# A change to a kernel

A Trainium2 kernel in Tile. Each change is traced through the code before it is run; then its result is given, and at the end why.

## The inputs

From the reference program:

~~~python
D_MODEL = 1024
BATCH = 1
SEQ = 512
DEPTH = 2
DEC_BATCH = 1
DEC_SEQ = 64
PAST_LEN = 512
CHUNK = 64
Q_BLOCK = 128
N_AB_LAYERS = (DEPTH + 1) // 2
N_SB_LAYERS = DEPTH // 2
N_SUB = 3
DN_HEADS = 8
DN_DK = 64
DN_DV = 64
DN_WIDTH = DN_HEADS * DN_DK
DN_CONV = 4
SC_WIDTH = D_MODEL // 2
SC_CONV = 3
AB_PROJ = 3 * DN_WIDTH + DN_HEADS * DN_DV + 2 * DN_HEADS + 3 * SC_WIDTH
AB_OUT = DN_HEADS * DN_DV + SC_WIDTH
SB_HEADS = 16
SB_DH = D_MODEL // SB_HEADS
SB_WIDTH = SB_HEADS * SB_DH
D_FF = 2816
NORM_EPS = 1e-6
kernel_name = 'hybrid_gdn_shortconv_stickbreak_stream_step'
~~~

The reference program's inputs, by name, type and shape:

~~~text
x_prompt: float32 [1, 512, 1024]
x_sample: float32 [1, 64, 1024]
c_prompt: float32 [1, 1024]
c_sample: float32 [1, 1024]
state_delta: float32 [1, 1, 8, 64, 64]
state_qkv_conv: float32 [1, 1, 3, 1536]
state_sconv: float32 [1, 1, 2, 512]
cache_k: float32 [1, 1, 16, 512, 64]
cache_v: float32 [1, 1, 16, 512, 64]
norm_g: float32 [2, 3, 1024]
ada_w: float32 [2, 1024, 9216]
ada_b: float32 [2, 9216]
ff_w_in: float32 [2, 2, 1024, 5632]
ff_w_out: float32 [2, 2, 2816, 1024]
ab_w_in: float32 [1, 1024, 3600]
ab_conv_qkv: float32 [1, 4, 1536]
dn_A_log: float32 [1, 8]
dn_dt_bias: float32 [1, 8]
dn_norm_g: float32 [1, 64]
sc_conv: float32 [1, 3, 512]
ab_w_out: float32 [1, 1024, 1024]
sb_w_qkv: float32 [1, 1024, 3072]
sb_w_out: float32 [1, 1024, 1024]
final_g: float32 [1024]
~~~

## The kernel

This version passes the check below. Parts that the changes do not touch are left out, as marked.

~~~python
from contextlib import ExitStack
import concourse.bass as bass
import concourse.tile as tile
from concourse import mybir
from concourse._compat import with_exitstack
import concourse._compat as _compat
def _warn_once_fixed(msg, *args, **kwargs):
    kwargs.pop("level", None)
    pass
_compat.warn_once_per_call_stack = _warn_once_fixed
_compat.log.warn_once_per_call_stack = _warn_once_fixed
try:
    import concourse.bass as _b
    _b.log.warn_once_per_call_stack = _warn_once_fixed
except Exception:
    pass
F32 = mybir.dt.float32
F32R = mybir.dt.float32r
BF = mybir.dt.bfloat16
I32 = mybir.dt.int32
AF = mybir.ActivationFunctionType
OP = mybir.AluOpType
AX = mybir.AxisListType
P = 128
NT = 576
NPR = 512
HALF = ((0, 288), (288, 576))
GROUPS = (((0, 288, 0),), ((288, 512, 0), (512, 576, 1)))
D = 1024
FF = 2816
CHUNKS = ((0, 8), (8, 8), (16, 6))
EPS = 1e-6
FIRST = "f0 00 f1 01 f2 s 02 f3 t 10 03 11 12 f4 13 04 14 f5 05 15 f6 06 16 f7 07 17"
RAW = 582
CV = 579
SOFF = 515
SEM = 200.0
SLACK = 500.0
LOV = ((),())
PK = ((1,5),(0,1))
LOLAG = 0
DSH = ((2, 4, 6), (1, 4, 6))
def plan():
    out = []
    def two(tiles):
        n = max(1, len(tiles) // 2)
        out.append([tiles[:n], tiles[n:]] if len(tiles) > 1 else [tiles])
    def ffn(f):
        for j0, nj in CHUNKS:
            for j in range(j0, j0 + nj):
                two([("in", f, tuple(range(8)), j * P), ("in", f, tuple(range(8)), FF + j * P)])
            ks = tuple(range(j0, j0 + nj))
            for ms in outs(nj):
                two([("out", f, ks, m * P) for m in ms])
    k8 = tuple(range(8))
    ffn(0)
    col = {"ab": "ab"}
    for i in range(4):
        col[f"q{i}"] = i * P
        col[f"k{i}"] = 512 + i * P
        col[f"v{i}"] = 1024 + i * P
        col[f"z{i}"] = 1536 + i * P
        col[f"B{i}"] = 2064 + i * P
        col[f"C{i}"] = 2576 + i * P
        col[f"x{i}"] = 3088 + i * P
    for pr in MIX0:
        two([("ab", 0, k8, col[n]) for n in pr])
    for ks in ABO:
        for ms in outs(len(ks)):
            two([("abo", 0, ks, m * P) for m in ms])
    ffn(1)
    ffn(2)
    for pr in MIX1:
        two([("sb", 0, k8, {"q": 0, "k": 1024, "v": 2048}[n[0]] + int(n[1:]) * P) for n in pr])
    for ks in SBO:
        for ms in outs(len(ks)):
            two([("sbo", 0, ks, m * P) for m in ms])
    ffn(3)
    return out
_m0 = ("ab k0 q0 v0 z0 C0 k1 x0 q1 v1 z1 z2 k2 q2 B0 C1 v2 x1 k3 C2 q3 v3 z3 x2 B1 C3 x3 B2 B3").split()
MIX0 = [tuple(_m0[i:i + 2]) for i in range(0, len(_m0), 2)]
_m1 = [f"{c}{i}" for i in range(8) for c in "qkv"]
MIX1 = [(_m1[i], _m1[i + 1]) for i in range(0, 24, 2)]
SBO = ((0, 1, 2, 3, 4), (5, 6, 7))
ABO = ((4, 5, 6, 7), (0, 1, 2, 3))
def blocks(gr):
    return sum(len(t[2]) for t in gr)
def outs(nk):
    n = 2 if nk > 4 else (4 if nk > 2 else 8)
    return [tuple(range(m, m + n)) for m in range(0, 8, n)]
class Model:
    def __init__(self):
        self.t = {"PE": 0.0, "DVE": 0.0, "ACT": 0.0, "POOL": 0.0, "SP": 0.0, "DMA": 0.0}
        self.w, self.r, self.base, self.ring = {}, {}, {}, {}
        self.table = None
    @staticmethod
    def region(ap):
        v = ap.ap
        if str(ap.space) == bass.MemoryType.DRAM:
            return 0, 1 << 40, 0, 1
        p, lo = divmod(ap.offset, v[0][0])
        return lo, lo + sum(abs(s) * (n - 1) for s, n in v[1:]) + 1, p, p + v[0][1]
    @staticmethod
    def size(ap):
        n = 1
        for _, c in ap.ap[1:]:
            n *= c
        return n
    def _end(self, table, ap, eng=None):
        lo, hi, p, q = self.region(ap)
        return max((e if eng is None else e + (130.0 if eng == f else SEM) for a, b, c, d, f, e in
                    table.get(ap.tensor.name, ()) if a < hi and lo < b and c < q and p < d), default=0.0)
    def ready(self, *aps):
        return max(self._end(self.w, ap) for ap in aps)
    def alloc(self, key, bufs, name):
        ring = self.ring.setdefault(key, [])
        if len(ring) >= bufs:
            old = ring.pop(0)
            ends = [row[-1] for t in (self.w, self.r) for row in t.pop(old, ())]
            self.base[name] = max(ends, default=0.0)
        ring.append(name)
    def free(self, key, bufs):
        ring = self.ring.get(key, [])
        if len(ring) < bufs:
            return 0.0
        return max((row[-1] for t in (self.w, self.r) for row in t.get(ring[0], ())), default=0.0)
    def issue(self, eng, outs, ins, cost):
        start = self.t[eng]
        for ap in ins:
            start = max(start, self._end(self.w, ap, eng))
            if str(ap.space) == bass.MemoryType.PSUM:
                ends = [row[-1] + SEM for row in self.r.get(ap.tensor.name, ()) if row[4] != eng]
                start = max([start] + ends)
        for ap in outs:
            start = max(start, self._end(self.w, ap), self._end(self.r, ap), self.base.get(ap.tensor.name, 0.0))
        end = start + cost
        self.t[eng] = end
        self.mark(outs, ins, end, eng)
        return end
    def mark(self, outs, ins, end, eng):
        for table, aps in ((self.w, outs), (self.r, ins)):
            for ap in aps:
                lo, hi, p, q = self.region(ap)
                rows = table.setdefault(ap.tensor.name, [])
                rows[:] = [x for x in rows if not (lo <= x[0] and x[1] <= hi and p <= x[2] and x[3] <= q)]
                rows.append((lo, hi, p, q, eng, end))
class Eng:
    def __init__(self, model, name, eng):
        self.m, self.name, self.eng = model, name, eng
    def __getattr__(self, op):
        real = getattr(self.eng, op)
        def call(*args, **kw):
            r = real(*args, **kw)
            aps = [x for x in args if hasattr(x, "tensor")]
            out = kw.get("out", aps[0])
            ins = aps[0 if "out" in kw else 1:] + [x for k, x in kw.items() if k not in ("out", "accum_out") and hasattr(x, "tensor")]
            outs = [out] + ([kw["accum_out"]] if "accum_out" in kw else [])
            if op == "activation" and args[2] not in (AF.Copy, AF.Identity, AF.Square, self.m.table):
                self.m.table = args[2]
                self.m.t["ACT"] += 1283.0
            self.m.issue(self.name, outs, ins, self.cost(op, out, ins))
            return r
        return call
    def cost(self, op, out, ins):
        n = Model.size(out)
        ps = any(str(x.space) == bass.MemoryType.PSUM for x in ins + [out])
        if self.name == "PE":
            if op == "transpose":
                return 107.0
            if ins[0].dtype == F32:
                return max(27.0, n * 1.667)
            return max(107.0, n * 0.417 + 3.0)
        if self.name == "ACT":
            return n * 0.833 + (51.0 if ps else 95.0)
        if self.name == "POOL":
            if op == "tensor_tensor" or op in ("tensor_mul", "tensor_add", "tensor_sub"):
                return n * 2.1 + 90.0
            return n * 1.0 + 90.0
        f = 130.0 if any(Model.size(x) == 1 for x in ins) and n > 1 else 65.0
        if op == "tensor_reduce":
            n = Model.size(ins[0])
        if op == "reciprocal":
            return n * 6.25 + 65.0
        if op in ("tensor_scalar", "tensor_copy", "memset") and not ps:
            return n * 0.52 + f
        return n * 1.04 + f
class Ring:
    def __init__(self, model, pool, bufs=1):
        self.m, self.pool, self.bufs = model, pool, bufs
    def tile(self, shape, dt, name, bufs=None):
        kw = {"bufs": bufs} if bufs else {}
        t = self.pool.tile(shape, dt, name=name, **kw)
        self.m.alloc((id(self), name), bufs or self.bufs, t.tensor.name)
        return t
    def free(self, name, bufs=None):
        return self.m.free((id(self), name), bufs or self.bufs)
class Sched:
    def __init__(self, model, room):
        self.m, self.room = model, room
        self.tasks = []
        self.running = False
    @property
    def clock(self):
        return self.m.t["PE"]
    def spawn(self, gen, at=0.0, low=False):
        t = [at, gen, False, low]
        self.tasks.append(t)
        self.tasks.sort(key=lambda v: v[3])
        return t
    def _step(self, t):
        self.running = True
        try:
            t[0] = next(t[1])
        except StopIteration:
            t[2] = True
            self.tasks.remove(t)
        self.running = False
    def tick(self):
        if self.running:
            return
        while True:
            due = [t for t in self.tasks if t[0] <= self.clock]
            if not due or self.room() > self.clock:
                return
            self._step(due[0])
    def finish(self, t):
        self.until(lambda: t[2])
    def until(self, done):
        while not done():
            u = min(self.tasks, key=lambda v: v[0])
            self.m.t["PE"] = max(self.clock, u[0], self.room())
            self._step(u)
@with_exitstack
def encoder_step(ctx: ExitStack, tc: tile.TileContext, a, o):
    nc = tc.nc
    M = Model()
# ... lines 237 to 243 left out
    base = Ring(M, ctx.enter_context(tc.tile_pool(name="base", bufs=1)), 1)
    wst = Ring(M, ctx.enter_context(tc.tile_pool(name="wst", bufs=3)), 3)
    wsp = Ring(M, ctx.enter_context(tc.tile_pool(name="wsp", bufs=4)), 4)
    psum = Ring(M, ctx.enter_context(tc.tile_pool(name="psum", bufs=4, space=bass.MemoryType.PSUM)), 4)
    S = Sched(M, lambda: psum.free("a"))
    dram = Ring(M, ctx.enter_context(tc.tile_pool(name="dram", bufs=2, space=bass.MemoryType.DRAM)), 2)
    ctx.enter_context(tc.manual_schedule())
    V, A, G, T = (Eng(M, n, e) for n, e in (("DVE", nc.vector), ("ACT", nc.scalar), ("POOL", nc.gpsimd),
                                            ("PE", nc.tensor)))
    def dma(out, in_, eng="SP"):
        (nc.sync if eng == "SP" else nc.scalar).dma_start(out, in_)
        outs, ins = ([x] if hasattr(x.tensor, "bufs") else [] for x in (out, in_))
        ap = (outs or ins)[0]
        start = M.issue(eng, outs, ins, 60.0)
        M.t["DMA"] = max(M.t["DMA"], start + 1300.0) + 4.0 * ap.ap[0][1] * Model.size(ap) / 300.0
        M.mark(outs, ins, M.t["DMA"] + 700.0, eng)
    NSM = a["small"].shape[1]
    x = base.tile([P, 8, NT], F32, name="x")
    small = base.tile([P, NSM], F32, name="small")
    cm = base.tile([P, 6, P], F32, name="cm")
    XH = base.tile([P, 8, NT], F32R, name="XH")
    XL = base.tile([P, 8, NT], F32R, name="XL")
    mod = base.tile([P, 2, 9, 8, 2], F32, name="mod")
    ones = base.tile([P, P], F32, name="ones")
# ... lines 268 to 288 left out
    def w_dma():
        if nxt[0] < len(grans):
            i, g = grans[nxt[0]]
            nxt[0] += 1
            n = blocks(pairs[i][g]) * P
            t = wst.tile([P, 1024], F32, name="stage")
            st[i, g] = t
            dma(t[:, :n], bass.AP(tensor=a["w"].tensor, offset=a["w"].offset + offs[i, g],
                                                ap=[[n, P], [1, n]]))
    def w_prep(i, g, E=None):
        if i >= len(pairs) or g >= len(pairs[i]):
            return
        h, l = wsp.tile([P, 1024], F32R, name="wh"), wsp.tile([P, 1024], F32R, name="wl")
        wt.setdefault(i, []).append((h, l))
        s = st.pop((i, g))
        n = blocks(pairs[i][g]) * P
        A.activation(h[:, :n], s[:, :n], AF.Copy)
        E = E or G if E or share[0] and M.t["POOL"] + 1.1 * n < M.t["DVE"] else V
        E.tensor_sub(l[:, :n], s[:, :n], h[:, :n].bitcast(F32))
        if not paused[0]:
            w_dma()
    pos = [0]
    def dense(evacs, ks=None, inter=False, mid=None):
# ... lines 312 to 315 left out
        for half, (t0, t1) in enumerate(HALF):
            if half == 1 and mid:
                mid()
            for q in range(n):
# ... lines 320 to 331 left out
                def mm(g, k):
# ... lines 333 to 337 left out
                    H, L = (XH, XL) if ks is None else SRC
                    if f:
                        ps[g] = psum.tile([P, 288], F32, name="d")
# ... lines 341 to 357 left out
    def dense_first(evacs, feed):
        pos[0] = 2
        ps = {}
        def mm(q, kt):
            for half, (t0, t1) in enumerate(HALF):
                for g in range(2):
                    wh, wl = wt[q][g]
                    c = kt * P
                    if (q, g, half) not in ps:
                        ps[q, g, half] = psum.tile([P, 288], F32, name="da"[q])
                    T.matmul(ps[q, g, half], wh[:, c:c + P], XH[:, kt, t0:t1], start=kt == 0, stop=False)
                    T.matmul(ps[q, g, half], wh[:, c:c + P], XL[:, kt, t0:t1], start=False, stop=False)
                    T.matmul(ps[q, g, half], wl[:, c:c + P], XH[:, kt, t0:t1], start=False, stop=kt == 7)
        for step in FIRST.split():
            if step[0] == "f":
                feed(int(step[1]))
# ... lines 374 to 389 left out
    SRC = [None, None]
    def rsqrt(v, y, t):
        V.tensor_scalar(y.bitcast(I32), v.bitcast(I32), -0.5, float(0x5F1FFFF9), op0=OP.mult, op1=OP.add)
        d = 3.17e-7
        for c1, c2 in ((0.703952253 * 2.38924456, -0.703952253), (1.5 * (1 + d), -0.5 * (1 + d))):
            V.tensor_mul(t, y, y)
            V.scalar_tensor_tensor(t, t, c2, v, op0=OP.mult, op1=OP.mult)
            V.scalar_tensor_tensor(y, t, c1, y, op0=OP.add, op1=OP.mult)
    acc = {}
    def stats(pool, m, half, E=G):
        t0, t1 = HALF[half]
        if m == 0:
            acc[half] = pool.tile([P, 288], F32, name=f"acc{half}")
            A.activation(acc[half], x[:, 0, t0:t1], AF.Square)
            return
        q = pool.tile([P, 288], F32, name="sq", bufs=2)
        A.activation(q, x[:, m, t0:t1], AF.Square)
        if m < 7:
            E.tensor_add(acc[half], acc[half], q)
        else:
            acc["last", half] = q
    def norm_r(pool, halves):
        n = 3 * len(halves)
        ps = psum.tile([P, 6], F32, name="a")[:96, :n]
        for j in range(n):
            half, js = halves[j // 3], slice(96 * (j % 3), 96 * (j % 3) + 96)
            T.matmul(ps[:, j:j + 1], acc[half][:, js], ones[:, 0:1], start=True, stop=False)
            T.matmul(ps[:, j:j + 1], acc["last", half][:, js], ones[:, 0:1], start=False, stop=True)
        v, t, r = (pool.tile([P, 6], F32, name=m, bufs=2)[:96, :n] for m in ("nv", "nt", "nr"))
        V.tensor_scalar(v, ps, 1.0 / D, EPS, op0=OP.mult, op1=OP.add)
        rsqrt(v, r, t)
        return r
    def spread(r):
        pb = psum.tile([P, 3, 96], F32, name="a")
        for j in range(3):
            T.matmul(pb[:, j], r[:, j:j + 1].to_broadcast([96, P]), ident[:96, :96], start=True, stop=True)
        return pb.rearrange("p j t -> p (j t)")
    def norm(pool, half, out):
        r = norm_r(pool, [half])
        yield M.ready(r)
        r = spread(r)
        late = []
        for kt in range(8):
            late.append(out(kt, half, r))
            if kt >= LOLAG:
                late.pop(0)()
            yield S.clock + 800.0
        for f in late:
            f()
    def modulated(pool, l, s, dsh=DSH):
        def out(kt, half, r):
            t0 = HALF[half][0]
            u = pool.tile([P, 288], F32, name="hf", bufs=5)
# ... lines 443 to 453 left out
            E = V if kt in LOV[half] else G
            return lambda: E.tensor_sub(XL[:, kt, t0:t0 + 288], u, XH[:, kt, t0:t0 + 288].bitcast(F32))
        return out
    def split(src, ks):
        for t0, t1 in HALF:
            for i in ks:
                A.activation(XH[:, i, t0:t1], src[:, i, t0:t1], AF.Copy)
                V.tensor_sub(XL[:, i, t0:t1], src[:, i, t0:t1], XH[:, i, t0:t1].bitcast(F32))
    def residual(l, s, m, half, ps):
        t0 = HALF[half][0]
        for c0, c1, g in GROUPS[half]:
            V.scalar_tensor_tensor(x[:, m, c0:c1], ps[:, c0 - t0:c1 - t0], mod[:, l, s * 3 + 2, m, g:g + 1],
                                   x[:, m, c0:c1], op0=OP.mult, op1=OP.add)
    aw = {}
    def ada_dma(pool, todo):
        if todo:
            l, n = todo.pop(0)
            aw[l, n] = pool.tile([P, D], F32, name="aw", bufs=3)
            dma(aw[l, n], a["ada"][l, n])
    def ada_tile(pool, cb, l, j, kt):
        w = aw.pop((l, j * 8 + kt))
        for g in range(2):
            jk = pool.tile([P, D], BF, name="jk")
            V.scalar_tensor_tensor(jk, w, 1.0, cb[:, g, :], op0=OP.mult, op1=OP.mult,
                                   accum_out=mod[:, l, j, kt, g:g + 1])
    def ada_end(l, j, k0=0, n=8):
        m = mod[:, l, j, k0:k0 + n]
        b = sm["ada_b"][:, l, j * 8 + k0:j * 8 + k0 + n].unsqueeze(2).to_broadcast([P, n, 2])
        V.tensor_add(m, m, b)
        s, kind = divmod(j, 3)
        if kind == 1:
            gn = sm["norm_g"][:, l * 3 + s, k0:k0 + n].unsqueeze(2).to_broadcast([P, n, 2])
            V.scalar_tensor_tensor(m, m, 1.0, gn, op0=OP.add, op1=OP.mult)
        if kind == 2 and s != 1:
            V.tensor_scalar(m, m, 0.5, None, op0=OP.mult)
# ... lines 489 to 502 left out
    def ada_cond(pool):
        cb = pool.tile([P, 2, D], F32, name="cb")
        dma(cb, bass.AP(tensor=a["c"].tensor, offset=a["c"].offset, ap=[[0, P], [D, 2], [1, D]]))
        A.activation(cb, cb, AF.Silu)
        return cb
    def last_pairs(pool, l, s, ks, out):
        task = {}
        def mk(ms):
            def evac(g, half, ps):
                residual(l, s, ms[g], half, ps)
                stats(pool, ms[g], half)
                if ms[g] == 7:
                    task[half] = S.spawn(norm_task(half))
            return evac
        def norm_task(half):
            yield M.ready(acc[half], acc["last", half])
            yield from norm(pool, half, out)
# ... lines 520 to 525 left out
    def start_sub(task, evacs):
        def mid():
            S.finish(task[1])
            hold[0] = False
        S.finish(task[0])
        dense(evacs, inter=True, mid=mid)
    def ffn(l, s, pool, task, out):
        for ci, (j0, nj) in enumerate(CHUNKS):
            HH = pool.tile([P, 8, NT], F32R, name="HH")
            HL = pool.tile([P, 8, NT], F32R, name="HL")
            for jj in range(nj):
                gate = {}
                def evac(g, half, ps, jj=jj, gate=gate):
                    t0, t1 = HALF[half]
                    if g == 0:
                        gate[half] = pool.tile([P, 288], F32, name="sg", bufs=2)
                        A.activation(gate[half], ps, AF.Silu)
                    else:
                        h = pool.tile([P, 288], F32, name="hm", bufs=2)
                        V.tensor_mul(h, gate[half], ps)
                        A.activation(HH[:, jj, t0:t1], h, AF.Copy)
                        V.tensor_sub(HL[:, jj, t0:t1], h, HH[:, jj, t0:t1].bitcast(F32))
                if ci == 0 and jj == 0:
                    ev0 = evac
                elif ci == 0 and jj == 1:
                    if callable(task):
                        dense_first([ev0, evac], task)
                    else:
                        start_sub(task, [ev0, evac])
                else:
                    dense(evac)
            SRC[0], SRC[1] = HH, HL
            ks = tuple(range(nj))
            if ci < 2:
                for ms in outs(nj):
                    dense(lambda g, half, ps: residual(l, s, ms[g], half, ps), ks=ks)
            else:
                return last_pairs(npool, l, s, ks, out)
    def mixer0(pool, task, npool):
        sy = pool.tile([P, 8, NT], F32, name="sy")
        gh = pool.tile([P, 5, 8], F32R, name="gh")
        gl = pool.tile([P, 5, 8], F32R, name="gl")
        LgtR = pool.tile([P, P], F32R, name="LgtR")
        LgbR = pool.tile([P, P], F32R, name="LgbR")
        A.activation(LgtR, Lgt, AF.Copy)
        A.activation(LgbR, Lgb, AF.Copy)
        EG = pool.tile([P, 3, 5, 8], F32, name="EG")
        B9 = pool.tile([P, 3, 4, 9], F32, name="B9")
        gs = pool.tile([P, 2, 4], F32, name="gs")
        cst = pool.tile([P, 12, 2, 3], F32, name="cst")
        sst = pool.tile([P, 4, 2, 2], F32, name="sst")
        prev = {}
        gdn_tasks = []
        def ab_task(ab):
            yield M.ready(ab[:64, 0:NT])
            pt = psum.tile([P, 5, 64], F32, name="a")
            for u in range(5):
                c = u * P
                if u < 4:
                    T.transpose(pt[:, u, :], ab[:64, c:c + P], ident[:64, :64])
                else:
                    for h in range(2):
                        T.matmul(pt[h * 64:h * 64 + 64, u, :], ab[:64, c:c + 64], ident[:64, :64], start=True, stop=True)
            tmp = t2k(P, 320).rearrange("p (i u h) -> p i u h", i=8, u=5)
            sa, beta, na, e, s1, p2, q, g = (tmp[:, i] for i in range(8))
# ... lines 591 to 596 left out
            xa = pool.tile([P, 8], F32, name="xa")
# ... lines 598 to 616 left out
            pg = psum.tile([P, 3, 5, 8], F32, name="a")
# ... lines 618 to 631 left out
        def raw_evac(i, raw, half, ps):
            if half == 0:
                G.memset(raw[:, 0:3], 0.0)
                G.tensor_copy(raw[:, 515:518], sm["sconv_qkv"][:, i])
                A.activation(raw[:, 3:291], ps, AF.Copy)
            else:
                A.activation(raw[:, 291:515], ps[:, 0:224], AF.Copy)
                A.activation(raw[:, 518:582], ps[:, 224:288], AF.Copy)
        def conv_task(c, i, raw, out):
            w = sm["w_qkv"][:, {"q": 0, "k": 4, "v": 8}[c] + i]
            for j in range(4):
                while M.t["DVE"] > S.clock + SLACK:
                    yield M.t["DVE"] - SLACK
                if j == 0:
                    V.tensor_scalar(out, raw[:, 0:CV], w[:, 0:1], None, op0=OP.mult)
                else:
                    V.scalar_tensor_tensor(out, raw[:, j:j + CV], w[:, j:j + 1], out, op0=OP.mult, op1=OP.add)
                yield S.clock
            yield M.ready(out)
            A.activation(out, out, AF.Silu)
        def raw_tile():
            S.until(lambda: sum(not t[2] for t in convs) < 3)
            return pool.tile([P, RAW], F32, name="raw", bufs=4)
        convs = []
        def conv(raw, out, w, taps, n):
            V.tensor_scalar(out, raw[:, 0:n], w[:, 0:1], None, op0=OP.mult)
            for j in range(1, taps):
                V.scalar_tensor_tensor(out, raw[:, j:j + n], w[:, j:j + 1], out, op0=OP.mult, op1=OP.add)
        KQ, VT, decay = {}, {}, {}
        lock = set()
        def take(k):
            while k in lock:
                yield S.clock + 300.0
            lock.add(k)
        xs = x.rearrange("p a b -> p (a b)")
        def own(p, name, shape, at):
            if p != 2:
                return pool.tile(shape, F32, name=name, bufs=2)
            n = shape[1] * (shape[2] if len(shape) > 2 else 1)
            v = xs[:, at:at + n]
            return v.rearrange("p (a b) -> p a b", b=shape[2]) if len(shape) > 2 else v
        def decay_task(p):
            while not prev["abt"][2] or p and p - 1 not in decay:
                yield S.clock + 300.0
            DM = {}
            rs2 = pool.tile([P, 2, 64], F32R, name="rs2")
# ... lines 678 to 682 left out
            pd = psum.tile([P, 64], F32, name="a")
            T.matmul(pd, LgbR, rs2[:, 0], start=True, stop=False)
            T.matmul(pd, LgbR, rs2[:, 1], start=False, stop=True)
            PS = pool.tile([P, P], F32, name="PS", bufs=3)
# ... lines 687 to 691 left out
            for h in range(2):
# ... lines 693 to 700 left out
                pd = psum.tile([P, 4, P], F32, name="a")
# ... lines 702 to 709 left out
        def t2k(parts, n, dt=F32):
            return pool.tile([P, NT], dt, name="t2k", bufs=3)[:parts, :n]
        def gdn_pair(p, kq, vt):
# ... lines 713 to 719 left out
            stok = pool.tile([P, 3, 64], F32, name="stok", bufs=3)
            nv = own(p, "nv", [P, 4, P], 2822)
            ssq = pool.tile([P, 18], F32, name="ssq")
            sq = t2k(P, 4 * P).rearrange("p (n t) -> p n t", t=P)
            pk = psum.tile([P, 4, P], F32, name="a")
# ... lines 725 to 730 left out
            pq = psum.tile([P, 4, P], F32, name="a")
# ... lines 732 to 736 left out
            pt = psum.tile([P, 3, 64], F32, name="a")
# ... lines 738 to 744 left out
            rs = pool.tile([P, 18], F32, name="rs", bufs=3)
            tt = pool.tile([P, 18], F32, name="tt")
            V.tensor_scalar(ssq, ssq, EPS, None, op0=OP.add)
            rsqrt(ssq, rs, tt)
            nrm = pool.tile([P, 9], F32, name="nrm")
            V.tensor_mul(nrm, ssq[:, 0:9], rs[:, 0:9])
            sc = pool.tile([P, 6, 9], F32, name="sc", bufs=3)
# ... lines 752 to 761 left out
            pv = psum.tile([P, 4, P], F32, name="a")
# ... lines 763 to 766 left out
            V.tensor_scalar(stok[:, 2], stok[:, 2], nrm[:, 8:9], None, op0=OP.mult)
            k3 = ktok.rearrange("p n (h d) -> p (n h) d", h=2)
            G.tensor_mul(k3, k3, c4[:, 0:8].unsqueeze(2).to_broadcast([P, 8, 64]))
            G.tensor_scalar(stok[:, 0], stok[:, 0], c4[:, 8:9], None, op0=OP.mult)
            nat = own(p, "nat", [P, 9, P], 1158)
            while p not in decay:
                yield S.clock + 500.0
            DM, PS = decay[p]
            for h in range(2):
                yield M.ready(DM[h])
                for n0 in (0, 2):
                    pk = psum.tile([P, 2, 2, P], F32, name="a")
# ... lines 779 to 791 left out
            pk = psum.tile([P, 2, 64], F32, name="a")
# ... lines 793 to 803 left out
        def each(f):
            for u in range(9):
                for r in r4:
                    f(u, r)
        def spill(src, dst):
            d = dram.tile([9, P, 32], F32, name="dz")
            rows, blk = d.rearrange("u p t -> p u t"), d.rearrange("u (b s) t -> (u b) s t", s=32)
            dma(rows if src.shape[0] == P else blk, src)
            dma(dst, rows if dst.shape[0] == P else blk)
        def inverse(nat):
            yield from take("solve")
            big = lambda n: pool.tile([P, 1024], F32, name="iz", bufs=2)[:n]
# ... lines 816 to 834 left out
            F, Ft = (pool.tile([P, 9, 32], F32, name=n) for n in ("iF", "iT"))
# ... lines 836 to 841 left out
            po = psum.tile([P, 9, 16], F32, name="a")
# ... lines 843 to 845 left out
            gt, g = (psum.tile([P, 9, 16], F32, name="a") for _ in range(2))
# ... lines 847 to 858 left out
            pa = psum.tile([P, 9, 32], F32, name="a")
# ... lines 860 to 866 left out
            pa = psum.tile([P, 9, 32], F32, name="a")
# ... lines 868 to 876 left out
            pa = psum.tile([P, 8, 64], F32, name="a")
# ... lines 878 to 882 left out
            pa = psum.tile([P, 8, 64], F32, name="a")
# ... lines 884 to 887 left out
        def gdn_chunks(p, ktok, stok, nv, sc, nat, DM, PS):
# ... lines 889 to 893 left out
            zst = pool.tile([P, 64], F32, name="zst")
            dma(zst, a["sdelta"][:, p])
            dst = pool.tile([P, 2, 64], F32, name="dst")
            yield M.ready(nat, zst)
            ot = pool.tile([P, 9, 64], F32, name="ot")
            u_s = pool.tile([P, 64], F32, name="us")
            x_s = pool.tile([P, 64], F32, name="xs")
            ps1 = psum.tile([P, 2, 64], F32, name="a")
            for r in hs:
                T.matmul(ps1[r, 0], kq[r, 0, SOFF:CV], zst[r], start=True, stop=True)
                T.matmul(ps1[r, 1], kq[r, 1, SOFF:CV], zst[r], start=True, stop=True)
            V.scalar_tensor_tensor(x_s, ps1[:, 0], neg[:, 8:9], stok[:, 2], op0=OP.mult, op1=OP.add)
            A.activation(ot[:, 8], ps1[:, 1], AF.Copy, scale=c6[:, 8:9])
            Sb = pool.tile([P, P], F32, name="Sb", bufs=2)
            for n in range(4):
                xr = pool.tile([P, 2, 64], F32, name="xr")
                cs = slice(n * P, (n + 1) * P)
                if n:
                    pa = psum.tile([P, 2, 64], F32, name="a")
                    T.matmul(pa, kq[:, 0, cs], Sb, start=True, stop=True)
                    for h in range(2):
                        ci = 2 * n + h
                        V.scalar_tensor_tensor(xr[:, h], pa[:, h], neg[:, ci:ci + 1], nv[:, n, h * 64:h * 64 + 64],
                                               op0=OP.mult, op1=OP.add)
                    pb = psum.tile([P, 2, 64], F32, name="a")
                    T.matmul(pb, kq[:, 1, cs], Sb, start=True, stop=True)
                    for h in range(2):
                        ci = 2 * n + h
                        A.activation(ot[:, ci], pb[:, h], AF.Copy, scale=c6[:, ci:ci + 1])
                    yield M.ready(xr)
                else:
                    yield M.ready(x_s)
                xv = xr if n else nv[:, 0].rearrange("p (h d) -> p h d", h=2)
                pu = psum.tile([P, 3, 64], F32, name="a")
                for h in range(2):
                    T.matmul(pu[:, h], nat[:, h * 4 + n], xv[:, h], start=True, stop=True)
                if n == 0:
                    T.matmul(pu[:, 2], nat[:, 8], x_s, start=True, stop=True)
                uu = pool.tile([P, 2, 64], F32, name="uu")
                for h in range(2):
                    ci = 2 * n + h
                    V.tensor_scalar(uu[:, h], pu[:, h], c3[:, ci:ci + 1], None, op0=OP.mult)
                if n == 0:
                    V.tensor_scalar(u_s, pu[:, 2], c3[:, 8:9], None, op0=OP.mult)
                yield M.ready(uu, u_s)
                pn = psum.tile([P, P], F32, name="a")
                T.matmul(pn, ktok[:, n], uu, start=True, stop=True)
                if n < 3:
                    Sn = pool.tile([P, P], F32, name="Sb", bufs=2)
                    G.memset(Sn[h0, h1], 0.0)
                    G.memset(Sn[h1, h0], 0.0)
                for h, r in enumerate(hs):
                    dst_ap = Sn[r, r] if n < 3 else dst[r, 0]
                    if n:
                        V.scalar_tensor_tensor(dst_ap, Sb[r, r], EG[r, 2, n, 2 * p + h:2 * p + h + 1], pn[r, r],
                                               op0=OP.mult, op1=OP.add)
                    else:
                        V.tensor_copy(dst_ap, pn[r, r])
                po = psum.tile([P, 3, 64], F32, name="a")
                for h in range(2):
                    T.matmul(po[:, h], DM[h][:, n], uu[:, h], start=True, stop=True)
                if n == 0:
                    T.matmul(po[:, 2], PS, u_s, start=True, stop=True)
                for h in range(2):
                    ci = 2 * n + h
                    if n:
                        V.scalar_tensor_tensor(ot[:, ci], po[:, h], c5[:, ci:ci + 1], ot[:, ci], op0=OP.mult, op1=OP.add)
                    else:
                        V.tensor_scalar(ot[:, ci], po[:, h], c5[:, ci:ci + 1], None, op0=OP.mult)
                if n == 0:
                    V.scalar_tensor_tensor(ot[:, 8], po[:, 2], c5[:, 8:9], ot[:, 8], op0=OP.mult, op1=OP.add)
                    pz = psum.tile([P, 64], F32, name="a")
                    for r in hs:
                        T.matmul(pz[r], stok[r, 0], u_s[r], start=True, stop=True)
                    for h, r in enumerate(hs):
                        V.scalar_tensor_tensor(dst[r, 1], zst[r], EG[r, 2, 4, 2 * p + h:2 * p + h + 1], pz[r],
                                               op0=OP.mult, op1=OP.add)
                if n < 3:
                    Sb = Sn
                yield M.ready(Sb) if n < 3 else S.clock
            dma(o["delta"][:, :, p], dst)
            so = t2k(P, 576).rearrange("p (n t) -> p n t", t=64)
            V.tensor_mul(so, ot, ot)
            vr = pool.tile([P, 9], F32, name="vr")
            V.tensor_reduce(vr, so, axis=AX.X, op=OP.add)
            V.tensor_scalar(vr, vr, 1.0 / 64.0, EPS, op0=OP.mult, op1=OP.add)
            ro = pool.tile([P, 9], F32, name="ro")
            rt = pool.tile([P, 9], F32, name="rt")
            rsqrt(vr, ro, rt)
            V.tensor_mul(ot, ot, ro.unsqueeze(2).to_broadcast([P, 9, 64]))
            while p not in zdone:
                yield S.clock + 2000.0
            yield M.ready(ot)
            pt = psum.tile([P, 4, P], F32, name="a")
            for n in range(4):
                T.transpose(pt[:, n, :], ot[:, 2 * n:2 * n + 2], ident)
            V.scalar_tensor_tensor(sy[:, p, 0:NPR], pt.rearrange("p n t -> p (n t)"), sm["dn_g"], sy[:, p, 0:NPR],
                                   op0=OP.mult, op1=OP.mult)
            pt = psum.tile([P, 64], F32, name="a")
            for r in hs:
                T.matmul(pt[r], ot[r, 8], ident[r, r], start=True, stop=True)
            lock.remove("chunk")
            V.scalar_tensor_tensor(sy[:, p, NPR:NT], pt, sm["dn_g"], sy[:, p, NPR:NT], op0=OP.mult, op1=OP.mult)
        zdone = set()
        raws, conv_in = {}, {}
        def evac_for(names):
            def evac(g, half, ps):
                nm = names[g]
                t0, t1 = HALF[half]
                c, i = nm[0], nm[1:]
                if nm == "ab":
                    if half == 0:
                        prev["ab"] = sy[:, 3]
                    A.activation(prev["ab"][:64, t0:t1], ps[:64], AF.Copy)
                    if half == 1:
                        prev["abt"] = S.spawn(ab_task(prev["ab"]))
                    return
                i = int(i)
                if c in "kqv":
                    if half == 0:
                        if c == "k":
                            if i == 3:
                                S.until(lambda: len(gdn_tasks) > 0 and gdn_tasks[0][2])
                            if i:
                                S.spawn(decay_task(i))
                            KQ[i] = own(i, "kq", [P, 2, CV], 0)
                        if c == "v":
                            VT[i] = raw_tile()[:, :CV]
                        raws[nm] = raw_tile()
                    ti = {"q": 0, "k": 4, "v": 8}[c] + i
                    raw_evac(ti, raws[nm], half, ps)
                    if half == 1:
                        raw = raws.pop(nm)
                        out = {"k": lambda: KQ[i][:, 0], "q": lambda: KQ[i][:, 1], "v": lambda: VT[i]}[c]()
                        G.tensor_copy(cst[:, ti, 0], raw[:, 512:515])
                        G.tensor_copy(cst[:, ti, 1], raw[:, 579:582])
                        convs.append(S.spawn(conv_task(c, i, raw, out), low=True))
                        if c == "v":
                            gdn_tasks.append(S.spawn(gdn_pair(i, KQ[i], VT[i])))
                elif c == "z":
                    A.activation(sy[:, i, t0:t1], ps, AF.Silu)
                    if half == 1:
                        zdone.add(i)
                elif c == "B":
                    if half == 0:
                        bt = raw_tile()[:, :NT]
                        conv_in["B", i] = bt
                    A.activation(conv_in["B", i][:, t0:t1], ps, AF.Copy)
                    if half == 1:
                        V.tensor_mul(sy[:, 4 + i], sy[:, 4 + i], conv_in["B", i])
                elif c == "C":
                    if half == 0:
                        conv_in["C"] = raw_tile()[:, :NT].rearrange("p (h t) -> p h t", h=2)
                    A.activation(conv_in["C"][:, half], ps, AF.Copy)
                elif c == "x":
                    if half == 0:
                        conv_in["x"] = raw_tile()
                        G.memset(conv_in["x"][:, 0:2], 0.0)
                        G.tensor_copy(conv_in["x"][:, 514:516], sm["sconv_sc"][:, i])
                        V.tensor_mul(conv_in["x"][:, 2:290], ps, conv_in["C"][:, 0])
                    else:
                        cx = conv_in["x"]
                        V.tensor_mul(cx[:, 290:514], ps[:, 0:224], conv_in["C"][:, 1, 0:224])
                        V.tensor_mul(cx[:, 516:580], ps[:, 224:288], conv_in["C"][:, 1, 224:288])
                        G.tensor_copy(sst[:, i, 0], cx[:, 512:514])
                        G.tensor_copy(sst[:, i, 1], cx[:, 578:580])
                        conv(cx, sy[:, 4 + i, 0:512], sm["w_sc"][:, i], 3, 512)
                        conv(cx[:, 514:580], sy[:, 4 + i, 512:576], sm["w_sc"][:, i], 3, 64)
            return evac
        for n, names in enumerate(MIX0):
            if n == 0:
                continue
            if n == 1:
                start_sub(task, [evac_for(MIX0[0]), evac_for(names)])
                share[0] = True
                xd = dram.tile([P, 8, NT], F32, name="xd")
                dma(xd, x)
            else:
                dense(evac_for(names))
        S.until(lambda: len(gdn_tasks) > 2 and gdn_tasks[2][2])
        dma(x, xd)
        split(sy, ABO[0])
        SRC[0], SRC[1] = XH, XL
        for ms in outs(4):
            dense(lambda g, half, ps: residual(0, 1, ms[g], half, ps), ks=ABO[0])
        S.until(lambda: len(gdn_tasks) > 3 and all(t[2] for t in gdn_tasks))
        split(sy, ABO[1])
        dma(o["qkvconv"], cst)
        dma(o["sconv"], sst)
        share[0] = False
        return last_pairs(npool, 0, 1, ABO[1], modulated(npool, 0, 2))
    def mixer1(pool, task, npool):
        so = pool.tile([P, 8, NT], F32, name="so")
        qbH = pool.tile([P, 9, P], F32R, name="qbH")
        qbL = pool.tile([P, 9, P], F32R, name="qbL")
        inv = pool.tile([P, 64], F32, name="inv")
        zf = pool.tile([P, 64], F32, name="zf")
        V.memset(zf, 0.0)
        for qb in (qbH, qbL):
            for h in range(2):
                r, c = slice(h * 64, h * 64 + 64), slice(64 - h * 64, 128 - h * 64)
                V.tensor_copy(qb[r, :, c], zf[r, None, :].to_broadcast([64, 9, 64]))
        visb = vis[:, 0:64]
        V.tensor_scalar(inv, visb, -1.0, 1.0, op0=OP.mult, op1=OP.add)
        att_tasks = []
        qkv = {}
        hs = (slice(0, 64), slice(64, 128))
        def att_pair(p, qf, kf, vf):
            while p and not att_tasks[p - 1][2]:
                yield S.clock + 300.0
            yield M.ready(qf, kf, vf)
            ck = pool.tile([P, NPR], F32, name="ck")
            dma(ck, a["ck"][p])
            vc = pool.tile([P, 4, P], F32, name="vc")
            dma(vc, a["cv"][p])
            dma(o["k"][p], kf)
            dma(o["v"][p], vf)
            kH = pool.tile([P, NT], F32R, name="kH")
            kL = pool.tile([P, NT], F32R, name="kL")
            cH = pool.tile([P, NPR], F32R, name="cH")
            cL = pool.tile([P, NPR], F32R, name="cL")
            A.activation(kH, kf, AF.Copy)
            V.tensor_sub(kL, kf, kH.bitcast(F32))
            for r in hs:
                dH = qbH[r, :, r]
                A.activation(dH, qf[r].rearrange("p (b t) -> p b t", t=64), AF.Copy)
                V.tensor_sub(qbL[r, :, r], qf[r].rearrange("p (b t) -> p b t", t=64), dH.bitcast(F32))
            vt = pool.tile([P, 5, P], F32, name="vtk")
            pt = psum.tile([P, 4, P], F32, name="a")
            for n in range(4):
                T.transpose(pt[:, n, :], vf[:, n * P:(n + 1) * P], ident)
            A.activation(vt[:, 0:4], pt, AF.Copy)
            pt = psum.tile([P, P], F32, name="a")
            T.transpose(pt[:64], vf[:, NPR:NT], ident)
            V.tensor_copy(vt[:64, 4], pt[:64])
            A.activation(cH, ck, AF.Copy)
            V.tensor_sub(cL, ck, cH.bitcast(F32))
            yield M.ready(cL)
            wts, sgs = {}, {}
            def scores(i):
                N = 64 * (i + 1) if i < 8 else NT
                sg = pool.tile([P, NT], F32, name="sg", bufs=2)
                sn = pool.tile([P, NT], F32, name="sn", bufs=2)
                parts = [(0, N, kH, kL, 0)] if i < 8 else [(0, NPR, cH, cL, 0), (NPR, NT, kH, kL, NPR)]
                for c0, c1, H, L, k0 in parts:
                    n = c1 - c0
                    ps = psum.tile([P, 512], F32, name="a")
                    for j, (q, k) in enumerate(((qbH, H), (qbH, L), (qbL, H))):
                        T.matmul(ps[:, :n], q[:, i], k[:, k0:k0 + n], start=j == 0, stop=j == 2)
                    A.activation(sg[:, c0:c1], ps[:, :n], AF.Sigmoid, scale=0.125)
                    A.activation(sn[:, c0:c1], ps[:, :n], AF.Sigmoid, scale=-0.125)
                G.tensor_mul(sg[:, N - 64:N], sg[:, N - 64:N], visb)
                G.tensor_mul(sn[:, N - 64:N], sn[:, N - 64:N], visb)
                G.tensor_add(sn[:, N - 64:N], sn[:, N - 64:N], inv)
                cp = pool.tile([P, NT + 1], F32, name="cp")
                V.memset(cp[:, N:N + 1], 1.0)
                rev = lambda t: bass.AP(tensor=t.tensor, offset=t.offset + N - 1, ap=[t.ap[0], [-1, N]])
                V.tensor_tensor_scan(rev(cp), rev(sn), ones[:, 0:1].to_broadcast([P, N]), 1.0, op0=OP.mult, op1=OP.mult)
                V.tensor_mul(sg[:, 0:N], sg[:, 0:N], cp[:, 1:N + 1])
                sgs[i] = sg
            def transp(i):
                sg = sgs.pop(i)
                N = 64 * (i + 1) if i < 8 else NT
                if i == 0:
                    wts[0] = pool.tile([P, 2, 2, 256], F32, name="wt0")
                if i == 4:
                    wts[1] = pool.tile([P, 4, 2, 256], F32, name="wt1")
                if i == 8:
                    wts[2] = pool.tile([P, 5, P], F32, name="wt2")
                nj = N // P
                pt = psum.tile([P, 4, P], F32, name="a")
                for j in range(nj):
                    T.transpose(pt[:, j, :], sg[:, j * P:(j + 1) * P], ident)
                if N % P:
                    pl = psum.tile([P, P], F32, name="a")
                    T.transpose(pl[:64], sg[:, nj * P:N], ident)
                if i < 8:
                    w = wts[i // 4]
                    qc = slice((i % 4) * 64, (i % 4) * 64 + 64)
                    if nj:
                        A.activation(w[:, 0:nj, :, qc], pt[:, 0:nj].rearrange("p j (h q) -> p j h q", h=2), AF.Copy)
                    if N % P:
                        G.memset(w[64:, nj, :, qc], 0.0)
                        V.tensor_copy(w[:64, nj, :, qc], pl[:64].rearrange("p (h q) -> p h q", h=2))
                else:
                    w = wts[2]
                    A.activation(w[:, 0:4], pt, AF.Copy)
                    V.tensor_copy(w[:64, 4], pl[:64])
            def pv(gi):
                po = psum.tile([P, 256], F32, name="a")
                w = wts.pop(gi)
                if gi < 2:
                    nj = 2 * gi + 2
                    for j in range(nj):
                        q0 = 128 if j == nj - 1 else 0
                        for h, r in enumerate(hs):
                            T.matmul(po[r, q0:], vt[:, j, r], w[:, j, h, q0:], start=j == 0, stop=j == nj - 1)
                    A.activation(so[:, p, gi * 256:gi * 256 + 256], po, AF.Copy)
                else:
                    for j in range(5):
                        for h, r in enumerate(hs):
                            if j < 4:
                                T.matmul(po[r, 0:64], vc[:, j, r], w[:, j, r], start=j == 0, stop=False)
                            else:
                                T.matmul(po[r, 0:64], vt[:64, 4, r], w[:64, 4, r], start=False, stop=True)
                    A.activation(so[:, p, NPR:NT], po[:, 0:64], AF.Copy)
            scores(0)
            yield M.ready(sgs[0])
            for i in range(9):
                if i < 8:
                    scores(i + 1)
                    yield M.ready(sgs[i])
                transp(i)
# ... lines 1207 to 1211 left out
        def evac_for(names):
            def evac(g, half, ps):
                nm = names[g]
                t0, t1 = HALF[half]
                c, i = nm[0], int(nm[1:])
                if half == 0:
                    if i > 2:
                        S.finish(att_tasks[i - 3])
                    qkv[nm] = pool.tile([P, NT], F32, name=c + "f", bufs=3)
                A.activation(qkv[nm][:, t0:t1], ps, AF.Copy)
                if c == "v" and half == 1:
                    att_tasks.append(S.spawn(att_pair(i, qkv.pop(f"q{i}"), qkv.pop(f"k{i}"), qkv.pop(f"v{i}"))))
# ... lines 1224 to 1232 left out
        for gi, ks in enumerate(SBO):
            S.finish(att_tasks[ks[-1]])
            split(so, ks)
            if gi < len(SBO) - 1:
                for ms in outs(len(ks)):
# ... lines 1238 to 1240 left out
    npool = Ring(M, ctx.enter_context(tc.tile_pool(name="npool", bufs=1)), 1)
    yo = {}
    def final(kt, half, r):
        t0, t1 = HALF[half]
        y = yo["y"]
        V.scalar_tensor_tensor(y[:, kt, t0:t1], x[:, kt, t0:t1], sm["final_g"][:, kt:kt + 1], r, op0=OP.mult, op1=OP.mult)
        if kt % 2:
            dma(o["y"][:, kt - 1:kt + 1, t0:t1], y[:, kt - 1:kt + 1, t0:t1])
        return lambda: None
    task = {}
    with tc.tile_pool(name="ada", bufs=1) as ap, tc.tile_pool(name="ffn", bufs=1) as fp:
        ap, fp = Ring(M, ap), Ring(M, fp)
        crow = [ap.tile([P, D], F32, name="awp", bufs=3)[0:1] for _ in range(2)]
# ... lines 1254 to 1259 left out
        for n in ("HH", "HL"):
            v = fp.tile([P, 8, NT], F32R, name=n).rearrange("p a b -> p (a b)")
            aws += [v[:, k * D:(k + 1) * D].bitcast(F32) for k in range(4)]
        def ada_load(kt):
            if kt < 8:
                aw[0, kt] = ap.tile([P, D], F32, name="aw", bufs=3)
                dma(aw[0, kt], a["ada"][0, kt])
        def shift(kt):
            ada_tile(ap, cb, 0, 0, kt)
            m = mod[:, 0, 0, kt]
            V.tensor_scalar(m, m, sm["ada_b"][:, 0, kt:kt + 1], None, op0=OP.add)
            ada_load(kt + 3)
# ... lines 1272 to 1279 left out
        cT = ap.tile([P, 8, 2], F32, name="cT")
        A.activation(cT, sm["cT"], AF.Silu)
        cb = ap.tile([P, 2, D], F32, name="cb")
        row = ap.tile([P, D], F32, name="awp", bufs=3)[:, :P]
        G.memset(row, 0.0)
        pbs = {}
        for g in range(2):
            for h in range(2):
                pbs[g, h] = psum.tile([P, 512], F32, name="a")
# ... lines 1289 to 1297 left out
        def scales(n):
            bank[:] = [psum.tile([P, 136], F32, name="a")]
            pr = bank[0][:, 0:128]
            for k in range(8):
                for i in range(4):
                    c = k % 2 * 512 + i * P
                    T.matmul(pr[32 * i:32 * i + 2], cT[:, k], aws[4 * n + k // 2][:, c:c + P], start=k == 0, stop=k == 7)
        def scales_out():
            pr, pc = bank[0][:, 0:128], bank[0][:, 128:136]
            for i in range(4):
                q = slice(32 * i, 32 * i + 2)
                A.activation(row[q], pr[q], AF.Copy)
            T.matmul(pc, row, sel, start=True, stop=True)
        def scales_end(n):
            V.tensor_copy(mod[:, 0, 1, 4 * n:4 * n + 4], bank[0][:, 128:136].rearrange("p (i g) -> p i g", g=2))
            ada_end(0, 1, 4 * n, 4)
# ... lines 1314 to 1322 left out
        for half in range(2):
            pb = spread(rr[:, 3 * half:3 * half + 3])
            r[half] = npool.tile([P, 288], F32, name=f"acc{half}")
# ... lines 1326 to 1329 left out
        def feed(kt):
            for half in range(2):
                out0(kt, half, r[half])()
            if kt in (1, 2):
                w_prep(1, kt - 1, G)
            if kt < 7:
                shift(kt + 1)
            if kt == 4:
                paused[0] = False
                for _ in range(2):
                    w_dma()
                dma(cm[:, 1:], a["cm"][:, 1:])
# ... lines 1342 to 1346 left out
    with tc.tile_pool(name="m0", bufs=1) as mp:
        mp = Ring(M, mp)
        task = mixer0(mp, task, npool)
    with tc.tile_pool(name="ada", bufs=1) as ap, tc.tile_pool(name="ffn", bufs=1) as fp:
# ... lines 1351 to 1356 left out
    with tc.tile_pool(name="m1", bufs=1) as mp:
        mp = Ring(M, mp)
        task = mixer1(mp, task, npool)
    with tc.tile_pool(name="ffn", bufs=1) as fp:
        fp = Ring(M, fp)
        yo["y"] = fp.tile([P, 8, NT], F32, name="yf")
# ... lines 1363 to 1365 left out
SMALL = [("ada_b", (2, 72)), ("norm_g", (6, 8)), ("final_g", (8,)), ("w_qkv", (12, 4)), ("w_sc", (4, 3)),
         ("dn_g", (1,)), ("dt_bias", (8,)), ("A_log", (8,)), ("sconv_qkv", (12, 3)), ("sconv_sc", (4, 2)), ("cT", (8, 2)), ("low", (1,))]
def kernel(**inputs):
# ... lines 1369 to 1376 left out
    for f in range(4):
        src["in", f] = a["ff_w_in"][f // 2, f % 2]
        src["out", f] = a["ff_w_out"][f // 2, f % 2]
    src["ab", 0] = a["ab_w_in"][0]
    src["abo", 0] = a["ab_w_out"][0]
    src["sb", 0] = a["sb_w_qkv"][0]
# ... lines 1383 to 1387 left out
    for pr in plan():
        for gr in pr:
            tiles = []
            for s, f, ks, c in gr:
                w = wab if c == "ab" else src[s, f][:, c:c + P]
                w = w[ks[0] * P:(ks[-1] + 1) * P]
                tiles.append(w.reshape(len(ks), P, P).transpose(1, 0, 2))
# ... lines 1395 to 1399 left out
    bc = lambda v: _np.tile(v.reshape(1, -1), (P, 1))
# ... lines 1401 to 1432 left out
    ia = {k: nc.dram_tensor(f"in_{k}", v.shape, _mybir.dt.from_np(v.dtype), kind="ExternalInput").ap()
          for k, v in arrays.items()}
    oa = {k: nc.dram_tensor(f"out_{k}", s, _mybir.dt.float32, kind="ExternalOutput").ap() for k, s in outs.items()}
# ... lines 1436 to 1452 left out
~~~

## The check

Each version is built for the chip and then run in the instruction-level simulator with its race detector on. The run must end, and the outputs must be finite and agree with the reference within bounds. A version can fail by a data race, a semaphore race, a deadlock, NaN or inf, wrong values, a read of memory that it has not written, or a refusal by the build. The simulator fills memory that was never written with NaN and refuses most reads of bytes that still belong to an earlier tile. Tile gives a tile its slot at its first write; tiles of one tag take their slots in the order in which the code first writes them, while other ready work may be reordered; a deadlock over slots is found when the kernel is built.

## Change 1, to the kernel above

~~~diff
--- before.py
+++ after.py
@@ -77,7 +77,7 @@
             two([("sbo", 0, ks, m * P) for m in ms])
     ffn(3)
     return out
-_m0 = ("ab k0 q0 v0 z0 C0 k1 x0 q1 v1 z1 z2 k2 q2 B0 C1 v2 x1 k3 C2 q3 v3 z3 x2 B1 C3 x3 B2 B3").split()
+_m0 = ("ab k0 q0 v0 z0 C0 k1 x0 q1 v1 z1 z2 k2 q2 B0 C1 v2 k3 x1 C2 q3 v3 x2 C3 B1 B2 x3 B3 z3").split()
 MIX0 = [tuple(_m0[i:i + 2]) for i in range(0, len(_m0), 2)]
 _m1 = [f"{c}{i}" for i in range(8) for c in "qkv"]
 MIX1 = [(_m1[i], _m1[i + 1]) for i in range(0, 24, 2)]
~~~

### Trace

1. The diff has one hunk, the string `_m0`.
 - Old tail after `C1`: `v2 x1 | k3 C2 | q3 v3 | z3 x2 | B1 C3 | x3 B2 | B3`.
 - New tail: `v2 k3 | x1 C2 | q3 v3 | x2 C3 | B1 B2 | x3 B3 | z3`.
 - It alters `MIX0`, which drives both the weight plan and `dense(evac_for(names))`. It touches the `raw` tag (4 slots), `sy`, `zdone` and the dictionary `conv_in`. No shape changes.

2. Is the list still complete, and do the weights follow? The moved names are v2, k3, x1, C2, q3, v3, x2, C3, B1, B2, x3, B3 and z3, each once on both sides. There are 29 names, so 14 pairs and a last single, as before. `plan()` and the mixer read the same `MIX0`, so weight columns and evacuations move together. Part of `dense` is left out; its printed loop is `for half, (t0, t1) in enumerate(HALF)` outermost, with the groups inside.

3. Does z3 in last place starve pair 3? `gdn_chunks` holds at `while p not in zdone`, and `zdone.add(i)` runs in half 1 of z3. The first wait after the loop names `gdn_tasks[2]`, the later one all tasks; both stand after the last `dense`. z3 also overwrites `sy[:, 3]`, the home of `prev["ab"]`. That write only moves later, and Tile tracks the overlap. This place is sound on the printed lines.

4. Do the B names still find their operand? B multiplies `sy[:, 4 + i]` in half 1, after `conv(...)` in half 1 of x. x1 precedes B1, and x2 precedes B2. In `(x3, B3)`, group 0 is x3, so its half 1 is expected before B3's half 1. The bt tiles are keyed `conv_in["B", i]`, so B1 and B2 in one pair do not collide.

5. Does k3 one pair earlier matter? Its half 0 runs `S.until(lambda: len(gdn_tasks) > 0 and gdn_tasks[0][2])`. Pair 0 was spawned at v0 and z0 has been evacuated, so that wait has its inputs. `KQ[3]` takes the `kq` ring of two, where pair 0's use has then ended.

6. Can the four `raw` slots lock up? From C1 the first writes are C1, VT2, v2 raw, k3 raw, x1. Strict rotation would give x1 the slot of C1, which x1 still reads. But the old order had C2, q3 raw, VT3, v3 raw, x2, the same distance of four, and that version builds. A strict rotation is therefore disproved by a concrete count, and x1 can take a slot freed by a finished conv such as v2's. Whether that conv is issued in time depends on left-out lines; a deadlock stays possible, not shown.

7. What does x read from C? C's half 0 runs `conv_in["C"] = raw_tile()[:, :NT]...`, under one key without an index; each half writes `conv_in["C"][:, half]`. x reads `conv_in["C"][:, 0]` in half 0 and `conv_in["C"][:, 1, ...]` in half 1. It therefore needs the same C tile bound across both of its halves.
 - First trip `(z0 C0)`, `(k1 x0)`: C0 is written in both halves before x0. Good.
 - Middle trip `(x1, C2)`: half 0, x1 reads `[:, 0]` of C1. Half 0, C2 rebinds `conv_in["C"]` to a new tile and writes columns 0..287. Half 1, x1 runs `V.tensor_mul(cx[:, 290:514], ps[:, 0:224], conv_in["C"][:, 1, 0:224])`, now on C2's tile, columns 288..511. Those are written only by C2's half-1 evacuation.

8. Could group order rescue it? If C2's half 1 were evacuated before x1's, the bytes would be written but would be C2's values, giving a wrong x1. With g 0 first, they are not written at all. In either order, half 0 of C2 precedes half 1 of x1 because the half loop is outermost. The second read, `[:, 1, 224:288]`, has the same fault. The slot held earlier `raw` tiles, so columns 288..575 are still an earlier tile's bytes, not fresh ones.

9. Last trips: `(x2, C3)` repeats the fault, since C3 rebinds the key between x2's halves. `(x3, B3)` is clean: no C follows.

10. The finding of step 7 lies on the Python order of evacuations, so it holds on every schedule. The slot deadlock of step 6 would come earlier, at build, but is only possible. The forecast is that x1's half-1 multiply reads C2's unwritten half and is refused as a read of another tile's data.

Verdict before the run: it reads memory that it has not written, or goes out of bounds (chance of passing: 3 in 100).

### Result

The version read memory that it had not written, or went out of bounds.

~~~text
RuntimeError: Attempt to read data for sbuf tensor raw_7486 (id: 794) accessed memory that's potentially conflicting with
  - raw_6910 (line 192, id: 751)
~~~

## Trying a fix

Step 7 found it: raw_7486 is the C tile bound between x1's halves, whose unwritten half still holds raw_6910's bytes; "line 192, id: 751" belongs to raw_6910. Each C needs its own key, for C3 too. Longer-lived C tiles then require convolutions and older VT tiles drained first.

~~~diff
--- before.py
+++ after.py
@@ -660,4 +660,5 @@
         KQ, VT, decay = {}, {}, {}
         lock = set()
+        vused = set()
         def take(k):
             while k in lock:
@@ -766,4 +767,5 @@
                          nrm[:, 0:8].unsqueeze(2).to_broadcast([P, 8, 64]))
             V.tensor_scalar(stok[:, 2], stok[:, 2], nrm[:, 8:9], None, op0=OP.mult)
+            vused.add(p)
             k3 = ktok.rearrange("p n (h d) -> p (n h) d", h=2)
             G.tensor_mul(k3, k3, c4[:, 0:8].unsqueeze(2).to_broadcast([P, 8, 64]))
@@ -1044,16 +1046,18 @@
                 elif c == "C":
                     if half == 0:
-                        conv_in["C"] = raw_tile()[:, :NT].rearrange("p (h t) -> p h t", h=2)
-                    A.activation(conv_in["C"][:, half], ps, AF.Copy)
+                        conv_in["C", i] = raw_tile()[:, :NT].rearrange("p (h t) -> p h t", h=2)
+                    A.activation(conv_in["C", i][:, half], ps, AF.Copy)
                 elif c == "x":
                     if half == 0:
+                        if names[-1][0] == "C":
+                            S.until(lambda: all(t[2] for t in convs) and all(k in vused for k in range(i + 1)))
                         conv_in["x"] = raw_tile()
                         G.memset(conv_in["x"][:, 0:2], 0.0)
                         G.tensor_copy(conv_in["x"][:, 514:516], sm["sconv_sc"][:, i])
-                        V.tensor_mul(conv_in["x"][:, 2:290], ps, conv_in["C"][:, 0])
+                        V.tensor_mul(conv_in["x"][:, 2:290], ps, conv_in["C", i][:, 0])
                     else:
                         cx = conv_in["x"]
-                        V.tensor_mul(cx[:, 290:514], ps[:, 0:224], conv_in["C"][:, 1, 0:224])
-                        V.tensor_mul(cx[:, 516:580], ps[:, 224:288], conv_in["C"][:, 1, 224:288])
+                        V.tensor_mul(cx[:, 290:514], ps[:, 0:224], conv_in["C", i][:, 1, 0:224])
+                        V.tensor_mul(cx[:, 516:580], ps[:, 224:288], conv_in["C", i][:, 1, 224:288])
                         G.tensor_copy(sst[:, i, 0], cx[:, 512:514])
                         G.tensor_copy(sst[:, i, 1], cx[:, 578:580])
~~~

Indexed keys make x1 and x2 read their own C tile in both halves. Each C now lives beside x and the next C, so three of the four `raw` slots are held, and the newest VT takes the fourth. The new wait drains the convolutions and older VT tiles before x is written. Risk remains where left-out lines of `gdn_pair` read `vt` after the marker, or hold a lock whose release needs a later evacuation. Both look unlikely. Chance of passing: 77 in 100.

The patched version passed the check.

The run confirms indexed keys together with the wait; it was not run on a chip. The keys are the cure. The `S.until` is not needed against that read; it makes room among the four `raw` slots. "require convolutions and older VT tiles drained first" is unproven, a guess at left-out `gdn_pair` lines. "Each C now lives beside x and the next C" is false: only C1 and C2 do.

## Why change 1 failed

The deciding rule is the order of the Python evacuations in the code: a consumer evacuated in two halves that reads the same tile in both needs one binding across both. Before the change each x was evacuated, in both halves, in a pair before the next C, so the single key sufficed. A chip would be harmed too, as the code shows: x1's second half would be multiplied by another tile's bytes instead of C1's (not run).

The trace in hindsight. Step 7 decided it, and step 8 rightly follows the two group orders. Step 2 is false in "The moved names are v2, k3, x1, C2, q3, v3, x2, C3, B1, B2, x3, B3 and z3": position by position only seven move, k3, x1, x2, C3, B2, B3 and z3; v2, C2, q3, v3, B1 and x3 stay in place. The count of 29 names and 14 pairs plus a single holds. Step 6 is false in "From C1 the first writes are C1, VT2, v2 raw, k3 raw, x1": that is the order of the `raw_tile()` calls. VT2 is first written in `conv_task`, spawned in v2's half 1, so after the half-0 writes of v2 raw and k3 raw. In the order of the calls its distance of four `raw` tiles recounts right, for C1 to x1 and for C2 to x2 in the old order. VT3 too is first written in its `conv_task`, and whether that comes before x2's first write rests on left-out lines, so the count does not disprove a rotation by first writes. Its deadlock doubt rested on left-out lines. The failing run reached a read, so its build found no cycle; the patched version, with the same order of calls, has none either. Group order within a half, in steps 4, 7 and 8, also rests on left-out lines of `dense`.

To carry over. When a list that sets evacuation order is permuted, check each dictionary entry kept under an unindexed key: in the order of the code, no new binding may come before the last read meant for the old one, here the second half of the consumer.
